# A change to a kernel

A Trainium2 kernel in raw Bass. Each change is traced through the code before it is run; then its result is given, and at the end why.

## The inputs

From the reference program:

~~~python
D_MODEL = 1024
BATCH = 1
SEQ = 512
DEPTH = 1
ATTN_HEADS = 8
HEAD_DIM = 64
ATTN_WIDTH = ATTN_HEADS * HEAD_DIM
CONV_WIDTH = D_MODEL - ATTN_WIDTH
CONV_KERNEL = 31
D_FF = 2816
FFN_KERNEL = 3
BLOCK_Q = 128
IN_WIDTH = 3 * ATTN_WIDTH + 2 * CONV_WIDTH
EPS = 1e-6
MIX_WIDTH = D_MODEL
HG_HEADS = 4
HG_DK = 128
HG_DV = 128
HG_KEY_WIDTH = HG_HEADS * HG_DK
HG_VAL_WIDTH = HG_HEADS * HG_DV
HG_CHUNK = 64
ATT_HEADS = 8
ATT_KV_HEADS = 2
ATT_GROUP = ATT_HEADS // ATT_KV_HEADS
ATT_HD = 64
ATT_Q_WIDTH = ATT_HEADS * ATT_HD
ATT_KV_WIDTH = ATT_KV_HEADS * ATT_HD
WINDOW = 128
ATT_BLOCK = 128
HG_COLS = 2 * HG_KEY_WIDTH + 2 * HG_VAL_WIDTH
ATT_COLS = ATT_Q_WIDTH + 2 * ATT_KV_WIDTH
IN_COLS = HG_COLS + ATT_COLS
CONV_W = 3
_drawn_inputs = setup_inputs
def setup_inputs(seed=0):
    out = dict(first_inputs(seed))
    for name, value in second_inputs(seed + 1).items():
        if name != "x":
            out[name + "_2"] = value
    return out
def setup_inputs(seed=0):
    import zlib
    import numpy as np
    out = dict(_drawn_inputs(seed))
    spreads = {}
    factors = {'norm1_g': 3.983,
     'q_norm_g': 8.0,
     'k_norm_g': 8.0,
     'conv_dw_b': 4.268,
     'conv_ln_g': 5.813,
     'conv_ln_b': 8.0,
     'norm2_g': 4.181,
     'ffn_dw_b': 8.0,
     'norm_mix_w_2': 3.323,
     'b_attn_2': 47.008,
     'hg_norm_w_2': 18.988,
     'sinks_2': 64.0,
     'norm_ffn_w_2': 12.406,
     'conv_b_2': 17.893,
     'final_norm_w_2': 22.957}
    for name, (base, spread) in spreads.items():
        noise = np.random.default_rng([zlib.crc32(name.encode()), seed]).standard_normal(out[name].shape)
        drawn = base * np.exp(spread * noise) if base else spread * noise
        out[name] = __import__('jax').numpy.asarray(drawn.astype(out[name].dtype))
    for name, factor in factors.items():
        out[name] = (out[name] * factor).astype(out[name].dtype)
    return out
~~~

## The kernel

This version passes the check below. Parts that the changes do not touch are left out, as marked.

~~~python
from contextlib import ExitStack
import concourse.bass as bass
from concourse import mybir
ALU = mybir.AluOpType
ACT = mybir.ActivationFunctionType
F32 = mybir.dt.float32
F32R = mybir.dt.float32r
I32 = mybir.dt.int32
AX = mybir.AxisListType
P = 128
SEQ = 512
TT = SEQ // P
DM = 1024
KD = DM // P
DFF = 2816
KF = DFF // P
NUP = KF // 2
EPS = 1e-6
CK = 31
CT = 4
PAD = CK - 1
NEG = -1e30
U_IN, U_OUT, U_UP, U_DOWN = 0, 20, 28, 72
U_IN2, U_OUT2, U_UP2, U_DOWN2, U_END = 94, 116, 124, 168, 190
C_N1, C_N2, C_NM, C_NF = 0, 8, 16, 24
C_CB, C_LG, C_LB, C_LL, C_HG = 32, 36, 40, 44, 52
# ... lines 27 to 35 stand in the diff
STATS = (0, 1, 4, 11, 14)
OUT_TILES = ((0, 0, 5), (1, 0, 6), (2, 0, 7), (3, 0, 0), (0, 1, 1), (1, 1, 2), (2, 1, 3), (3, 1, 4))
ZOFF = (0, 640, 1024, 512)
ZLEN = (512, 384, 256, 128)
ZW = 1280
# ... lines 41 to 45 left out
):
    with ExitStack() as ctx:
        def sb(name, shape, dt=F32, stack=ctx):
            return stack.enter_context(nc.sbuf_tensor(name, shape, dt))
        def sem(name):
            return ctx.enter_context(nc.semaphore(name))
        xT = sb("xT", [P, KD, SEQ])
        h_hi = sb("h_hi", [P, KD, SEQ], F32R)
        h_lo = sb("h_lo", [P, KD, SEQ], F32R)
# ... lines 55 to 58 left out
        ones = sb("ones", [P, P])
        par = sb("par", [P, 4, P])
        small = sb("small", [P, 64])
        stat, rstd, ss0, mhalf = (small[:, 4 * n:4 * n + 4] for n in range(4))
        sinkb, gq8 = small[:, 16:24], small[:, 24:25]
        sq = sb("sq", [P, 2, SEQ])
        diag = sb("diag", [P, TT, P])
        htmp = sb("htmp", [P, 2, SEQ])
        rbs = sb("rbs", [P, SEQ])
        with ExitStack() as early:
            glu = sb("glu", [P, CT, PAD + SEQ + 2], stack=early)
            cy = sb("cy", [P, CT, SEQ], stack=early)
            qk = sb("qk", [P, 8, SEQ], stack=early)
            vtok = sb("vtok", [P, TT, SEQ], stack=early)
            sel = sb("sel", [P, 8, 16], stack=early)
            selT = sb("selT", [16, 8, P], stack=early)
            nvar = sb("nvar", [16, 3, SEQ], stack=early)
            lnone = sb("lnone", [P, P], stack=early)
            nmask = sb("nmask", [P, P], stack=early)
            nmask2 = sb("nmask2", [P, 2, P], F32R, stack=early)
            identr = sb("identr", [P, P], F32R, stack=early)
            ntri_f = sb("ntri_f", [P, P], stack=early)
            ntri = sb("ntri", [P, P], F32R, stack=early)
            nones = sb("nones", [P, P], F32R, stack=early)
            with ExitStack() as start:
# ... lines 84 to 92 stand in the diff
            m_hi = sb("m_hi", [P, 4, SEQ], F32R, stack=mid)
            m_lo = sb("m_lo", [P, 4, SEQ], F32R, stack=mid)
            kT = sb("kT", [P, 2, SEQ], stack=mid)
            vT = sb("vT", [P, SEQ], stack=mid)
            vt2 = sb("vt2", [P, TT, P], stack=mid)
# ... lines 98 to 101 left out
            vh = sb("vh", [P, TT, SEQ], stack=mid)
# ... lines 103 to 106 left out
            with ExitStack() as sliding:
# ... lines 108 to 121 left out
        ps = ctx.enter_context(nc.psum_tensor("ps", [P, 8, SEQ], F32))
        s_raw = [sem(f"s_raw{n}") for n in range(2)]
        s_hi = sem("s_hi")
        s_lo = sem("s_lo")
        s_used = sem("s_used")
# ... lines 127 to 138 left out
        s_par = sem("s_par")
# ... lines 140 to 142 left out
        s_x = sem("s_x")
        s_sq = sem("s_sq")
        s_acc = sem("s_acc")
        s_stat = sem("s_stat")
# ... lines 147 to 149 left out
        s_rb = sem("s_rb")
# ... lines 151 to 154 left out
        s_hlo = sem("s_hlo")
        s_take = sem("s_take")
        s_glu = sem("s_glu")
        s_tap = sem("s_tap")
        s_qsq = sem("s_qsq")
        s_qst = sem("s_qst")
        s_qv = sem("s_qv")
        s_qr = sem("s_qr")
        s_qb = sem("s_qb")
        s_qn = sem("s_qn")
        s_vt = sem("s_vt")
        s_vc = sem("s_vc")
        s_z = sem("s_z")
        s_ab = sem("s_ab")
        s_l = sem("s_l")
        s_sp = sem("s_sp")
        s_spl = sem("s_spl")
        s_tail = sem("s_tail")
        s_w = sem("s_w")
# ... lines 174 to 180 stand in the diff
        s_ls = sem("s_ls")
        s_clo = sem("s_clo")
        s_out = sem("s_out")
        s_t0 = sem("s_t0")
# ... lines 185 to 232 left out
        s_fin = sem("s_fin")
        s_fin2 = sem("s_fin2")
        s_st = sem("s_st")
        def halves(t, m):
# ... lines 237 to 242 stand in the diff
        def unit_raw(u, down):
            pair = w_raw[:, (u // 2) % 2, :]
            if down:
                return pair.rearrange("p (c n) -> p c n", c=2)[:, u % 2, :]
# ... lines 247 to 254 left out
        def _(sp):
            def pair(p, src, at=None, first=False):
                slot = p % 2 if at is None else at
                if not first:
                    sp.wait_ge(s_lo, 2 * p - 2)
# ... lines 260 to 262 left out
                return w[0].rearrange("(k p) n -> p k n", p=P)[:, :, bass.ds(c0, 2 * P)]
            def rows(w, k0):
                return w[0].rearrange("(k p) n -> p k n", p=P)[:, bass.ds(k0, 2), :]
            for t in range(TT):
# ... lines 267 to 273 stand in the diff
            for r0, a in ((C_N2, norm2_g), (C_NM, norm_mix_w_2), (C_NF, norm_ffn_w_2),
                          (C_CB, conv_dw_b), (C_LG, conv_ln_g), (C_LB, conv_ln_b), (C_LL, lb_logits_2),
                          (C_HG, hg_norm_w_2), (C_FB, ffn_dw_b), (C_FB2, conv_b_2), (C_BA, b_attn_2),
                          (C_FN, final_norm_w_2.rearrange("(l n) -> l n", l=1))):
                row(0, r0, a.rearrange("l (c p) -> (l c) p", p=P))
            for r0, a in ((C_QG, q_norm_g), (C_KG, k_norm_g)):
                row(0, r0, a, 0)
                row(0, r0, a, 64)
            for t, a in ((1, ffn_dw_w), (2, conv_w_2), (3, conv_dw_w)):
                row(t, 0, a.rearrange("l k (c p) -> (l k c) p", p=P))
            pair(1, cols(w_in, in_cols[1]), first=True)
            sp.dma_start(sinkb[:], sinks_2.to_broadcast([P, 8])).then_inc(s_sink, 16)
            for n in range(2, len(in_cols)):
                pair(n, cols(w_in, in_cols[n]))
            for n in range(4):
                pair(U_OUT // 2 + n, cols(w_out, 256 * n))
# ... lines 290 to 312 left out
        def _(pool):
# ... lines 314 to 337 left out
            def rest(at, i=0):
                pool.wait_ge(s_hi, at + 4 * i + 1)
                down = is_down(at)
                pool.tensor_tensor(unit_view(w_lo, at, down), unit_raw(at, down),
                                   unit_view(w_hi, at, down).bitcast(F32), ALU.subtract).then_inc(s_lo, 1)
# ... lines 343 to 353 left out
            pool.wait_ge(s_lo, 2)
            rests(U_IN + 2, 2)
            pool.memset(selT[:], 1.0).then_inc(s_const, 1)
            pool.wait_ge(s_const, 14)
            pool.affine_select(out=selT[:], in_=selT[:], compare_op=ALU.is_ge, fill=0.0, base=0,
                               pattern=[[P, 8], [1, P]], channel_multiplier=-64).then_inc(s_const, 1)
            pool.wait_ge(s_const, 15)
            pool.affine_select(out=selT[:], in_=selT[:], compare_op=ALU.is_ge, fill=0.0, base=63,
# ... lines 362 to 395 stand in the diff
                    pool.wait_ge(s_acc, 5 * (n - 1) + m - 1)
                pool.tensor_tensor(htmp[:, 0, :], htmp[:, 0, :], sq[:, m % 2, :], ALU.add).then_inc(s_acc, 1)
            def projected(n, u0):
# ... lines 399 to 402 left out
            projected(1, U_OUT + 4)
# ... lines 404 to 412 left out
            pool.wait_ge(s_used, U_IN2)
            steps = [s_gc, 0]
            def link(ins):
                steps[1] += 1
                ins.then_inc(s_gc, 1)
                pool.wait_ge(s_gc, steps[1])
# ... lines 419 to 461 left out
        def _(act):
            def table(n):
                act.add_instruction(mybir.InstLoadActFuncSet(name=nc.get_next_instruction_name(),
                                                             act_func_set_id=n, ins=[], outs=[]))
            def lead(at, i=0):
                act.wait_ge(s_raw[(at // 2) % 2], 16 * (at // 4 + 1) + 16 * i)
                if at >= 4:
                    act.wait_ge(s_used, at + 4 * i - 3)
                down = is_down(at)
                act.activation(unit_view(w_hi, at, down), unit_raw(at, down), ACT.Copy).then_inc(s_hi, 1)
# ... lines 472 to 475 left out
            for half in range(2):
                act.wait_ge(s_xr, 2 * TT - 1 + half)
                act.activation(xT[:, 4 * half:4 * half + 4, (TT - 1) * P:], chunks(ps[:, 2 + half, :]),
                               ACT.Copy).then_inc(s_xTa, 1)
            act.wait_ge(s_par, 1)
            for k in range(KD):
# ... lines 482 to 484 left out
                act.activation(h_hi[:, k, :], ps[:, 4 + k % 4, :], ACT.Copy,
                               scale=par[:, 0, C_N1 + k:C_N1 + k + 1]).then_inc(s_hhi, 1)
            lead(2)
            lead(3)
            def norm_hi(n):
                for k in range(KD):
                    act.wait_ge(s_ht, k + 1)
                    act.activation(h_hi[:, k, :], htmp[:, k % 2, :], ACT.Copy).then_inc(s_hhi, 1)
            def gain_hi(n, gcol):
                act.wait_ge(s_x, 8 * n)
                for k in range(KD):
                    act.activation(h_hi[:, k, :], xT[:, k, :], ACT.Copy,
                                   scale=par[:, 0, gcol + k:gcol + k + 1]).then_inc(s_hhi, 1)
            for i in range(2):
                for c in range(4):
                    u = 4 * i + c
                    act.wait_ge(s_used, u + 1)
                    if c < 2:
                        act.activation(cy[:, 2 * i + c, :], ps[:, c, :], ACT.Sigmoid).then_inc(s_take, 1)
# ... lines 504 to 566 stand in the diff
                    act.wait_ge(s_stat, STATS[n])
                else:
                    act.wait_ge(s_acc, 5 * (n - 1) + m - 2)
                act.activation(sq[:, m % 2, :] if m else htmp[:, 0, :], xT[:, m, :], ACT.Square).then_inc(s_sq, 1)
            def projected(n, u0, gcol):
                for m in range(KD - 1):
                    lead(u0 + m)
# ... lines 574 to 576 left out
                lead(u0 + KD - 1)
            projected(1, U_OUT + 4, C_N2)
            def ffn(lay, u0, wcol, bcol):
                def quad(i, leads, wait=True):
                    j0 = KF * lay + 2 * i
                    def tap0(c):
                        act.activation(cv[:, c, :], ps[:, c, :], ACT.Identity,
                                       scale=par[:, 1 + lay, bass.ds(2 * KF + 2 * i + c, 1)],
                                       bias=par[:, 0, bass.ds(bcol + 2 * i + c, 1)]).then_inc(s_t0, 1)
                    def silu(c):
                        act.wait_ge(s_conv, j0 + c + 1)
                        act.activation(cv[:, c, :], cv[:, c, :], ACT.Silu).then_inc(s_silu, 1)
                    def hi(c):
                        act.wait_ge(s_gv, j0 + c + 1)
                        act.activation(a_hi[:, bass.ds(2 * i + c, 1), :].rearrange("p a n -> p (a n)"),
                                       cv[:, c, :], ACT.Copy).then_inc(s_ahi, 1)
                    for c in range(4):
                        act.wait_ge(s_used, u0 + 4 * i + c + 1)
# ... lines 595 to 630 left out
            def bias(c):
# ... lines 632 to 748 left out
            for n in range(1, 8, 2):
                t, half, bank = OUT_TILES[n]
# ... lines 751 to 753 left out
        def _(dve):
            counts = {}
            def link(ins, s, base=0):
                counts[s] = counts.get(s, base) + 1
                ins.then_inc(s, 1)
                dve.wait_ge(s, counts[s])
# ... lines 760 to 799 left out
            dve.tensor_copy(nmask2[:], nmask[:, None, :].to_broadcast([P, 2, P])).then_inc(s_cdve, 1)
            for t, n in enumerate(PROWS):
                c = KD if t == 0 else 0
                dve.wait_ge(s_pp, len(PROWS))
                dve.tensor_copy(par[:, t, c:n], ps[:, 3, t * P + c:t * P + n]).then_inc(s_par, 1)
            dve.wait_ge(s_par, 5)
            dve.tensor_scalar(gq8[:], par[:, 0, C_QG:C_QG + 1], 0.125, None, ALU.mult).then_inc(s_cdve, 1)
            def spread(n):
                dve.wait_ge(s_rstd, n)
                dve.tensor_tensor(diag[:], ident[:, None, :].to_broadcast([P, TT, P]),
                                  rstd[:, :, None].to_broadcast([P, TT, P]), ALU.mult).then_inc(s_diag, 1)
            def variance(src, div):
                dve.tensor_scalar(stat[:], src, 1.0 / div, EPS, ALU.mult, ALU.add).then_inc(s_var, 1)
            def normalize(n, rb_n, gcol, bank):
                def rest(k):
                    dve.wait_ge(s_hhi, KD * n + k + 1)
                    dve.tensor_tensor(h_lo[:, k, :], htmp[:, k % 2, :], h_hi[:, k, :].bitcast(F32),
                                      ALU.subtract).then_inc(s_hlo, 1)
                dve.wait_ge(s_rb, rb_n)
                for k in range(KD):
                    if k >= 2:
                        dve.wait_ge(s_hlo, KD * n + k - 1)
                    dve.scalar_tensor_tensor(htmp[:, k % 2, :], xT[:, k, :], par[:, 0, gcol + k:gcol + k + 1],
                                             ps[:, bank, :], ALU.mult, ALU.mult).then_inc(s_ht, 1)
                    if k >= 1:
                        rest(k - 1)
                rest(KD - 1)
            def gain_lo(n, gcol):
                for k in range(KD):
# ... lines 829 to 887 stand in the diff
            def norm(n, rb_n, gcol):
                dve.wait_ge(s_stat, STATS[n] + 3)
                variance(ps[:, 4, 0:TT], DM)
                if gcol is not None:
                    spread(rb_n)
                    normalize(n, rb_n, gcol, 5)
            def norm_later(n, rb_n, gcol, lay):
                gain_lo(n, gcol)
                dve.wait_ge(s_stat, STATS[n] + 3)
                variance(ps[:, 4, 0:TT], DM)
                spread(rb_n)
                if lay:
                    dve.wait_ge(s_scaled, 4 * NUP)
                dve.wait_ge(s_rb, rb_n)
# ... lines 902 to 906 left out
            def ffn(lay):
                def quad(i):
                    j0 = KF * lay + 2 * i
                    def scaled(c):
                        dve.wait_ge(s_used, (U_UP2 if lay else U_UP) + 4 * i + c + 1)
# ... lines 912 to 959 left out
            def maxima(n):
                g = n % 2
                p, w = sm[:, n % 2], smx[:, n % 2]
                lo = P if n < 2 else 0
# ... lines 964 to 1104 left out
            for n in range(0, 8, 2):
                t, half, bank = OUT_TILES[n]
# ... lines 1107 to 1110 left out
        def _(pe):
            def unit_mms(bank, at, k, first, last, hi=h_hi, lo=h_lo, used=False):
                whi, wlo = (unit_view(w, at, False)[:, k, :] for w in (w_hi, w_lo))
                pe.matmul(ps[:, bank, :], whi, hi[:, k, :], start=first, stop=False, skip_group_check=True)
                pe.matmul(ps[:, bank, :], whi, lo[:, k, :], start=False, stop=False, skip_group_check=True)
                mm = pe.matmul(ps[:, bank, :], wlo, hi[:, k, :], start=False, stop=last, skip_group_check=True)
                if used:
                    mm.then_inc(s_used, 1)
            def unit(at, bank, i=0, order=range(KD)):
                pe.wait_ge(s_lo, at + 4 * i + 1)
                for n, k in enumerate(order):
                    unit_mms(bank, at, k, n == 0, n == KD - 1, used=(n == KD - 1))
# ... lines 1123 to 1151 left out
            def scaled_transposes(m):
                if m == 3:
                    pe.wait_ge(s_par, 1)
                if m >= 4:
                    pe.wait_ge(s_hlo, m - 3)
# ... lines 1157 to 1163 left out
            def spread(n, bank):
                pe.wait_ge(s_diag, n)
                pe.matmul(ps[:, bank, :], ones[:], diag[:].rearrange("p t n -> p (t n)"),
                          start=True, stop=True, skip_group_check=True).then_inc(s_rb, 1)
            pe.wait_ge(s_lo, 1)
            for k in range(KD):
                pe.wait_ge(s_hlo, k + 1)
                for c in range(2):
                    if k == 0 and c == 1:
                        pe.wait_ge(s_lo, 2)
                    unit_mms(c, U_IN + c, k, k == 0, k == KD - 1, used=(k == KD - 1))
                if k < 4:
                    scaled_transposes(k + 4)
            pe.wait_ge(s_xTa, 2)
            pe.wait_ge(s_prow, 16 * NPROW)
            for t, n in enumerate(PROWS):
                pe.transpose(ps[:, 3, t * P:t * P + n], prow[0:n, t, :], ident[0:n, 0:n]).then_inc(s_pp, 1)
# ... lines 1181 to 1190 stand in the diff
                        rhs = w[:, :, k * P:(k + 1) * P]
                        mm = pe.matmul(ps[:, t, :].rearrange("p (s n) -> p s n", n=P), a[:, k, t * P:(t + 1) * P], rhs,
# ... lines 1193 to 1225 stand in the diff
                    for b2 in range(b, 4):
                        o = ZOFF[b] + P * (b2 - b)
                        for part in (sp_hi, sp_lo):
                            mm = pe.matmul(zps(h)[:, o:o + ZLEN[b2]], (ntri if b2 == b else nones)[:],
# ... lines 1230 to 1280 stand in the diff
                    sums(4, htmp[:, 0, :], True, False)
# ... lines 1282 to 1298 stand in the diff
                pair_first(u0, n, (0, 1), {3: lambda: stream_sums(n, 7)})
                pe.wait_ge(s_lo, u0 + 3)
                for k in range(KD):
                    if k == 4:
                        spread(rb_n, 5)
                    unit_mms(2, u0 + 2, k, k == 0, k == KD - 1, used=(k == KD - 1))
                unit(u0 + 3, 3)
                with pe.Fori(1, NUP) as i:
                    for c in range(4):
                        pe.wait_ge(s_conv if c < 2 else s_gv, KF * lay + 2 * i + c % 2 - 1)
                        unit(u0 + c, c, i)
            def down(lay, u0, n, m_done, between=lambda: None):
                def product(at, k, m, first=False):
                    hi, lo = (a[:, bass.ds(k, 1), :].rearrange("p a n -> p (a n)") for a in (a_hi, a_lo))
                    whi, wlo = (unit_view(w, at, True) for w in (w_hi, w_lo))
                    for w, a, st in ((whi, hi, first), (whi, lo, False), (wlo, hi, False)):
                        mm = pe.matmul(ps[:, (m + 4) % 8, :], w[:, m * P:(m + 1) * P], a, start=st, stop=False,
                                       skip_group_check=True)
                    return mm
                def ktile(at, k, i=0, first=False):
                    pe.wait_ge(s_lo, at + 4 * i + 1)
# ... lines 1320 to 1380 left out
            def sliding_outputs(n):
                b, g = n // 2, n % 2
                pe.wait_ge(s_pT, n + 1 if n < 2 else 2 * n)
                first = 1 if n < 2 else 0
# ... lines 1385 to 1550 left out
~~~

## The check

Each version is built for the chip and then run in the instruction-level simulator with its race detector on. The run must end, and the outputs must be finite and agree with the reference within bounds. A version can fail by a data race, a semaphore race, a deadlock, NaN or inf, wrong values, a read of memory that it has not written, or a refusal by the build. The simulator fills memory that was never written with NaN and refuses most reads of bytes that still belong to an earlier tile.

## Change 1, to the kernel above

~~~diff
--- before.py
+++ after.py
@@ -27,9 +27,10 @@
 C_FB, C_FB2, C_QG, C_KG, C_BA, C_FN = 53, 75, 97, 98, 99, 105
 PROWS = (113, 66, 66, 124)
 NPROW = 19
-OUT_BANK = (0, 1, 2, 7, 0, 1, 2, 3)
+OUT_BANK = (0, 1, 2, 3, 6, 7, 0, 1)
 AH = 8
-LN_STEPS = 14
+GROUPS = ((0, 4, 1, 5), (2, 6, 3, 7))
+QK_TILE = {8: 0, 9: 1, 10: 4, 11: 5, 16: 2, 17: 3, 18: 6, 19: 7}
 GC = 27
 FILL = (1, 3, 5, 7, 12, 17, 22, 27)
 FILL_K = (4, 4) * 4 + (2, 2, 1, 2, 1) * 4
@@ -84,9 +85,7 @@
                 xtok = sb("xtok", [P, TT, DM], stack=start)
                 xs = sb("xs", [P, TT, DM], stack=start)
                 prow = sb("prow", [P, 4, P], stack=start)
-            with ExitStack() as projecting:
-                sqk = sb("sqk", [P, 8, SEQ], stack=projecting)
-            zl = sb("zl", [P, 3, ZW], stack=early)
+            zl = sb("zl", [P, 4, ZW], stack=early)
             sp_hi = sb("sp_hi", [P, 2, ZW], F32R, stack=early)
             sp_lo = sb("sp_lo", [P, 2, ZW], F32R, stack=early)
         with ExitStack() as mid:
@@ -174,7 +173,8 @@
         s_pv = sem("s_pv")
         s_mhi = sem("s_mhi")
         s_mlo = sem("s_mlo")
-        s_ln = sem("s_ln")
+        s_chi = sem("s_chi")
+        s_lsq = sem("s_lsq")
         s_mean = sem("s_mean")
         s_lc = sem("s_lc")
         s_ly = sem("s_ly")
@@ -237,6 +237,8 @@
             return t.rearrange("p (n two m) -> p n two m", two=2, m=m)
         def chunks(t):
             return t.rearrange("p (c n) -> p c n", n=P)
+        def sqk(n):
+            return (sq if n < 2 else htmp)[:, n % 2, :]
         def zps(h):
             b = 3 * (h % 2)
             return ps[:, b:b + 3, :].rearrange("p b n -> p (b n)")[:, 0:ZW]
@@ -267,7 +269,7 @@
                 sp.dma_start(xtok[:, t, :], x[0, t * P:(t + 1) * P, :]).then_inc(s_xin[t], 16)
             sp.dma_start(prow[C_N1:C_N1 + KD, 0, :], norm1_g.rearrange("l (c p) -> (l c) p", p=P)).then_inc(s_g1, 16)
             A0, B0, V0 = 1536, 2048, 1024
-            in_cols = [B0, A0, B0 + 256, A0 + 256, 0, 256, 512, 768, V0, V0 + 256]
+            in_cols = [B0, A0, B0 + 256, A0 + 256, 0, 512, V0, V0 + 256, 256, 768]
             pair(0, cols(w_in, in_cols[0]), first=True)
             def row(t, r0, src, c0=0):
                 sp.dma_start(prow[r0:r0 + src.shape[0], t, c0:c0 + src.shape[1]], src).then_inc(s_prow, 16)
@@ -362,34 +364,7 @@
                                pattern=[[-P, 8], [-1, P]], channel_multiplier=64).then_inc(s_const, 1)
             rests(U_IN + 4, 16)
             rests(U_OUT, 4)
-            n_ln = [0]
-            def step(ins):
-                n_ln[0] += 1
-                ins.then_inc(s_ln, 1)
-                pool.wait_ge(s_ln, n_ln[0])
-            total, row = sq[:, 0, :], sq[:, 1, :]
-            pool.wait_ge(s_tap, 4 * CK)
-            step(pool.tensor_tensor(total, cy[:, 0, :], cy[:, 1, :], ALU.add))
-            for c in (2, 3):
-                step(pool.tensor_tensor(total, total, cy[:, c, :], ALU.add))
-            pool.wait_ge(s_lc, 1)
-            for c in range(CT):
-                pool.tensor_tensor(cy[:, c, :], cy[:, c, :], row, ALU.subtract).then_inc(s_ln, 1)
-                n_ln[0] += 1
-            pool.wait_ge(s_ln, n_ln[0])
-            step(pool.tensor_tensor(total, cy[:, 0, :], cy[:, 0, :], ALU.mult))
-            for c in range(1, CT):
-                step(pool.tensor_tensor(htmp[:, c % 2, :], cy[:, c, :], cy[:, c, :], ALU.mult))
-                step(pool.tensor_tensor(total, total, htmp[:, c % 2, :], ALU.add))
-            assert n_ln[0] == LN_STEPS
             inverse_root(1)
-            pool.wait_ge(s_lc, 2)
-            for c in range(CT):
-                pool.tensor_tensor(cy[:, c, :], cy[:, c, :], row, ALU.mult).then_inc(s_ly, 1)
-            for c in range(CT):
-                pool.wait_ge(s_mhi, 2 + c + 1)
-                pool.tensor_tensor(h_lo[:, CT + c, :], cy[:, c, :], h_hi[:, CT + c, :].bitcast(F32),
-                                   ALU.subtract).then_inc(s_clo, 1)
             def add_squares(n, m):
                 pool.wait_ge(s_sq, 8 * (n - 1) + m + 1)
                 if m > 1:
@@ -504,63 +479,96 @@
                     else:
                         act.activation(glu[:, 2 * i + c - 2, PAD:PAD + SEQ], ps[:, c, :], ACT.Copy).then_inc(s_take, 1)
                     lead(u + 4)
-            act.wait_ge(s_par, 5)
-            for u in range(8, 16):
+            def take_qk(u, bank):
                 act.wait_ge(s_used, u + 1)
-                act.activation(qk[:, u - 8, :], ps[:, u % 4, :], ACT.Copy).then_inc(s_take, 1)
-                lead(u + 4)
-                act.wait_ge(s_take, u + 1)
-                act.activation(sqk[:, u - 8, :], qk[:, u - 8, :], ACT.Square).then_inc(s_qsq, 1)
+                act.activation(qk[:, QK_TILE[u], :], ps[:, bank, :], ACT.Copy).then_inc(s_take, 1)
+            def square_qk(u, n):
+                act.wait_ge(s_take, n)
+                act.activation(sqk(u % 4), qk[:, QK_TILE[u], :], ACT.Square).then_inc(s_qsq, 1)
+            def scale_root(g):
+                act.wait_ge(s_qv, 5 * g + 1)
+                act.activation(nvar[:, 1, :], nvar[:, 0, :], ACT.Ln).then_inc(s_qr, 1)
+                act.wait_ge(s_qr, 2 * g + 1)
+                act.activation(nvar[:, 1, :], nvar[:, 1, :], ACT.Exp, scale=-0.5).then_inc(s_qr, 1)
             def value(t):
                 if t < TT - 1:
                     act.wait_ge(s_vt, t + 1)
                 else:
-                    act.wait_ge(s_used, 20)
+                    act.wait_ge(s_used, 16)
                 act.activation(vtok[:, t, :], ps[:, t, :], ACT.Copy).then_inc(s_vc, 1)
-            value(0)
-            value(1)
+            def front(h):
+                z = zl[:, h % 4, :]
+                act.wait_ge(s_z, h + 1)
+                if h >= 4:
+                    act.wait_ge(s_pv, (h - 4) // 2 + 1)
+                act.activation(z, zps(h), ACT.Abs).then_inc(s_ab, 1)
+                act.wait_ge(s_ab, 2 * h + 1)
+                act.activation(z, z, ACT.Exp, scale=-1.0).then_inc(s_ab, 1)
+                act.wait_ge(s_ab, 2 * h + 2)
+                act.activation(z, z, ACT.Ln, bias=1.0).then_inc(s_l, 1)
+            def weights(h):
+                act.wait_ge(s_tail, h + 1)
+                act.activation(zl[:, h % 4, :], zps(h), ACT.Exp).then_inc(s_w, 1)
+            def attended_hi(p):
+                act.wait_ge(s_pv, p + 1)
+                act.activation(h_hi[:, p, :], ps[:, 7, :], ACT.Copy).then_inc(s_mhi, 1)
+            for u in range(8, 12):
+                take_qk(u, u % 4)
+                lead(u + 4)
+                square_qk(u, u + 1)
             table(6)
-            act.wait_ge(s_qv, 1)
-            act.activation(nvar[:, 1, :], nvar[:, 0, :], ACT.Ln).then_inc(s_qr, 1)
-            act.wait_ge(s_qr, 1)
-            act.activation(nvar[:, 1, :], nvar[:, 1, :], ACT.Exp, scale=-0.5).then_inc(s_qr, 1)
-            value(2)
-            value(3)
-            for u in range(U_OUT, U_OUT + 4):
-                lead(u)
-            for s in range(AH + 3):
-                if s >= 3 and (s - 3) % 2 == 1:
-                    j = (s - 3) // 2
-                    act.wait_ge(s_pv, 2 * j + 2)
-                    act.activation(h_hi[:, j, :], ps[:, 6, :], ACT.Copy).then_inc(s_mhi, 1)
-                if s == 2:
-                    act.wait_ge(s_mean, 1)
-                    act.activation(sq[:, 1, :], ps[:, 7, :], ACT.Copy).then_inc(s_lc, 1)
-                if s == 6:
-                    act.wait_ge(s_rb, 1)
-                    act.activation(sq[:, 1, :], ps[:, 7, :], ACT.Copy).then_inc(s_lc, 1)
-                if s < AH:
-                    z = zl[:, s % 3, :]
-                    act.wait_ge(s_z, s + 1)
-                    if s >= 3:
-                        act.wait_ge(s_pv, s - 2)
-                    act.activation(z, zps(s), ACT.Abs).then_inc(s_ab, 1)
-                    act.wait_ge(s_ab, 2 * s + 1)
-                    act.activation(z, z, ACT.Exp, scale=-1.0).then_inc(s_ab, 1)
-                    act.wait_ge(s_ab, 2 * s + 2)
-                    act.activation(z, z, ACT.Ln, bias=1.0).then_inc(s_l, 1)
-                if 1 <= s <= AH:
-                    act.wait_ge(s_tail, s)
-                    act.activation(zl[:, (s - 1) % 3, :], zps(s - 1), ACT.Exp).then_inc(s_w, 1)
-                if s == 7:
-                    for c in range(CT):
-                        act.wait_ge(s_ly, c + 1)
-                        act.activation(cy[:, c, :], cy[:, c, :], ACT.Silu, scale=par[:, 0, C_LG + c:C_LG + c + 1],
-                                       bias=par[:, 0, C_LB + c:C_LB + c + 1]).then_inc(s_ls, 1)
-                    for c in range(CT):
-                        act.wait_ge(s_ls, c + 1)
-                        act.activation(h_hi[:, CT + c, :], cy[:, c, :], ACT.Copy).then_inc(s_mhi, 1)
-                    table(6)
+            scale_root(0)
+            for t in range(TT):
+                value(t)
+            lead(16)
+            lead(17)
+            front(0)
+            front(1)
+            lead(18)
+            lead(19)
+            take_qk(16, 7)
+            act.wait_ge(s_qst, 1)
+            square_qk(16, 13)
+            weights(0)
+            take_qk(17, 6)
+            square_qk(17, 14)
+            weights(1)
+            front(2)
+            front(3)
+            take_qk(18, 7)
+            square_qk(18, 15)
+            take_qk(19, 6)
+            square_qk(19, 16)
+            weights(2)
+            lead(20)
+            lead(21)
+            scale_root(1)
+            weights(3)
+            attended_hi(0)
+            front(4)
+            front(5)
+            attended_hi(1)
+            weights(4)
+            weights(5)
+            front(6)
+            front(7)
+            act.wait_ge(s_qst, 2)
+            for c in range(CT):
+                act.wait_ge(s_lc, c + 1)
+                act.activation(sqk(c), cy[:, c, :], ACT.Square).then_inc(s_lsq, 1)
+            attended_hi(2)
+            lead(22)
+            weights(6)
+            lead(23)
+            weights(7)
+            for c in range(CT):
+                act.wait_ge(s_ly, c + 1)
+                act.activation(cy[:, c, :], cy[:, c, :], ACT.Silu, scale=par[:, 0, C_LG + c:C_LG + c + 1],
+                               bias=par[:, 0, C_LB + c:C_LB + c + 1]).then_inc(s_ls, 1)
+            attended_hi(3)
+            for c in range(CT):
+                act.wait_ge(s_ls, c + 1)
+                act.activation(h_hi[:, CT + c, :], cy[:, c, :], ACT.Copy).then_inc(s_chi, 1)
             def squares(n, m):
                 act.wait_ge(s_x, 8 * (n - 1) + m + 1)
                 if m < 3:
@@ -829,59 +837,102 @@
                     dve.wait_ge(s_hhi, KD * n + k + 1)
                     dve.scalar_tensor_tensor(h_lo[:, k, :], xT[:, k, :], par[:, 0, gcol + k:gcol + k + 1],
                                              h_hi[:, k, :].bitcast(F32), ALU.mult, ALU.subtract).then_inc(s_hlo, 1)
-            for i in range(2):
-                dve.wait_ge(s_take, 8 * i // 2 + 4)
+            def gate(i):
+                dve.wait_ge(s_take, 4 * i + 4)
                 for c in range(2):
                     j = 2 * i + c
                     dve.tensor_tensor(glu[:, j, PAD:PAD + SEQ], glu[:, j, PAD:PAD + SEQ], cy[:, j, :],
                                       ALU.mult).then_inc(s_glu, 1)
                 dve.wait_ge(s_glu, 2 * i + 2)
-                t0 = 2 * CK * i
-                for c in range(2):
-                    j = 2 * i + c
-                    dve.tensor_scalar(ps[:, 6 + c, :], glu[:, j, 0:SEQ], par[:, 3, j:j + 1],
+            def tap(i, n, c):
+                j = 2 * i + c
+                total = ps[:, 6 + c, :] if i == 0 else cy[:, j, :]
+                if n == 0:
+                    dve.tensor_scalar(total, glu[:, j, 0:SEQ], par[:, 3, j:j + 1],
                                       par[:, 0, C_CB + j:C_CB + j + 1], ALU.mult, ALU.add).then_inc(s_tap, 1)
-                for n in range(1, CK):
+                    return
+                dve.wait_ge(s_tap, 2 * CK * i + 2 * n + c - 1)
+                dve.scalar_tensor_tensor(cy[:, j, :] if n == PAD else total, glu[:, j, n:n + SEQ],
+                                         par[:, 3, 4 * n + j:4 * n + j + 1], total,
+                                         ALU.mult, ALU.add).then_inc(s_tap, 1)
+            def taps(i, n0, n1):
+                for n in range(n0, n1):
                     for c in range(2):
-                        j = 2 * i + c
-                        dve.wait_ge(s_tap, t0 + 2 * n + c - 1)
-                        dve.scalar_tensor_tensor(
-                            cy[:, j, :] if n == PAD else ps[:, 6 + c, :], glu[:, j, n:n + SEQ],
-                            par[:, 3, 4 * n + j:4 * n + j + 1], ps[:, 6 + c, :],
-                            ALU.mult, ALU.add).then_inc(s_tap, 1)
-            dve.wait_ge(s_qst, 1)
-            link(dve.tensor_scalar(nvar[:, 0, :], ps[0:16, 4, :], 1.0 / 64, EPS, ALU.mult, ALU.add), s_qv)
-            dve.wait_ge(s_qr, 2)
-            link(dve.tensor_tensor(nvar[:, 2, :], nvar[:, 1, :], nvar[:, 1, :], ALU.mult), s_qv)
-            link(dve.tensor_tensor(nvar[:, 2, :], nvar[:, 2, :], nvar[:, 0, :], ALU.mult), s_qv)
-            link(dve.tensor_scalar(nvar[:, 2, :], nvar[:, 2, :], -0.5, 1.5, ALU.mult, ALU.add), s_qv)
-            link(dve.tensor_tensor(nvar[:, 1, :], nvar[:, 1, :], nvar[:, 2, :], ALU.mult), s_qv)
+                        tap(i, n, c)
+            def scale_variance(g):
+                dve.wait_ge(s_qst, g + 1)
+                link(dve.tensor_scalar(nvar[:, 0, :], ps[0:16, 4 + 2 * g, :], 1.0 / 64, EPS, ALU.mult, ALU.add), s_qv)
+            def scale_refine(g):
+                dve.wait_ge(s_qr, 2 * g + 2)
+                link(dve.tensor_tensor(nvar[:, 2, :], nvar[:, 1, :], nvar[:, 1, :], ALU.mult), s_qv)
+                link(dve.tensor_tensor(nvar[:, 2, :], nvar[:, 2, :], nvar[:, 0, :], ALU.mult), s_qv)
+                link(dve.tensor_scalar(nvar[:, 2, :], nvar[:, 2, :], -0.5, 1.5, ALU.mult, ALU.add), s_qv)
+                link(dve.tensor_tensor(nvar[:, 1, :], nvar[:, 1, :], nvar[:, 2, :], ALU.mult), s_qv)
+            def scale_qk(n):
+                g, j = n // 4, GROUPS[n // 4][n % 4]
+                w = gq8[:, 0:1] if j < 4 else par[:, 0, C_KG:C_KG + 1]
+                dve.wait_ge(s_qb, n + 1)
+                dve.scalar_tensor_tensor(qk[:, j, :], qk[:, j, :], w, ps[:, 4 + 2 * g + n % 2, :],
+                                         ALU.mult, ALU.mult).then_inc(s_qn, 1)
+            def head(h):
+                z = zl[:, h % 4, :]
+                dve.wait_ge(s_l, h + 1)
+                link(dve.scalar_tensor_tensor(z, zps(h), 0.0, z, ALU.max, ALU.add), s_sp)
+                if h >= 2:
+                    dve.wait_ge(s_tail, h - 1)
+                link(dve.tensor_copy(sp_hi[:, h % 2, :], z), s_sp)
+                dve.tensor_tensor(sp_lo[:, h % 2, :], z, sp_hi[:, h % 2, :].bitcast(F32),
+                                  ALU.subtract).then_inc(s_spl, 1)
+            def attended_lo(p):
+                dve.wait_ge(s_mhi, p + 1)
+                dve.tensor_tensor(h_lo[:, p, :], ps[:, 7, :], h_hi[:, p, :].bitcast(F32),
+                                  ALU.subtract).then_inc(s_mlo, 1)
+            gate(0)
+            taps(0, 0, CK)
+            gate(1)
+            scale_variance(0)
+            taps(1, 0, 1)
+            scale_refine(0)
+            taps(1, 1, 4)
             dve.wait_ge(s_cdve, 5)
-            for j in range(8):
-                g = gq8[:, 0:1] if j < 4 else par[:, 0, C_KG:C_KG + 1]
-                dve.wait_ge(s_qb, j + 1)
-                dve.scalar_tensor_tensor(qk[:, j, :], qk[:, j, :], g, ps[:, 4 + j % 4, :],
-                                         ALU.mult, ALU.mult).then_inc(s_qn, 1)
-            for s in range(AH + 3):
-                if s >= 3 and (s - 3) % 2 == 1:
-                    j = (s - 3) // 2
-                    dve.wait_ge(s_mhi, j + 1 + (CT if j >= 2 else 0))
-                    dve.tensor_tensor(h_lo[:, j, :], ps[:, 6, :], h_hi[:, j, :].bitcast(F32),
-                                      ALU.subtract).then_inc(s_mlo, 1)
-                if s == 4:
-                    dve.wait_ge(s_stat, 1)
-                    variance(ps[:, 7, 0:TT], CT * P)
-                if s < AH:
-                    z = zl[:, s % 3, :]
-                    dve.wait_ge(s_l, s + 1)
-                    link(dve.scalar_tensor_tensor(z, zps(s), 0.0, z, ALU.max, ALU.add), s_sp)
-                    if s >= 2:
-                        dve.wait_ge(s_tail, s - 1)
-                    link(dve.tensor_copy(sp_hi[:, s % 2, :], z), s_sp)
-                    dve.tensor_tensor(sp_lo[:, s % 2, :], z, sp_hi[:, s % 2, :].bitcast(F32),
-                                      ALU.subtract).then_inc(s_spl, 1)
-                if s == 4:
-                    spread(1)
+            for n in range(4):
+                scale_qk(n)
+            taps(1, 4, 14)
+            head(0)
+            head(1)
+            taps(1, 14, 23)
+            head(2)
+            head(3)
+            taps(1, 23, 26)
+            scale_variance(1)
+            taps(1, 26, 27)
+            scale_refine(1)
+            scale_qk(4)
+            attended_lo(0)
+            scale_qk(5)
+            scale_qk(6)
+            scale_qk(7)
+            taps(1, 27, CK)
+            head(4)
+            head(5)
+            dve.wait_ge(s_mean, 1)
+            for c in range(CT):
+                dve.tensor_tensor(cy[:, c, :], cy[:, c, :], ps[:, 6, :], ALU.subtract).then_inc(s_lc, 1)
+            attended_lo(1)
+            head(6)
+            head(7)
+            attended_lo(2)
+            dve.wait_ge(s_stat, 1)
+            variance(ps[:, 6, 0:TT], CT * P)
+            spread(1)
+            dve.wait_ge(s_rb, 1)
+            for c in range(CT):
+                dve.tensor_tensor(cy[:, c, :], cy[:, c, :], ps[:, 6, :], ALU.mult).then_inc(s_ly, 1)
+            attended_lo(3)
+            for c in range(CT):
+                dve.wait_ge(s_chi, c + 1)
+                dve.tensor_tensor(h_lo[:, CT + c, :], cy[:, c, :], h_hi[:, CT + c, :].bitcast(F32),
+                                  ALU.subtract).then_inc(s_clo, 1)
             def residual(m, bank, sem, value):
                 dve.wait_ge(sem, value)
                 dve.tensor_tensor(xT[:, m, :], xT[:, m, :], ps[:, bank, :], ALU.add).then_inc(s_x, 1)
@@ -1181,10 +1232,9 @@
             unit(U_IN + 2, 2)
             pe.wait_ge(s_par, 5)
             unit(U_IN + 3, 3)
-            with pe.Fori(1, 4) as i:
-                for c in range(4):
-                    pe.wait_ge(s_take, 4 * i + c - 3)
-                    unit(U_IN + c, c, i)
+            for u in range(4, 12):
+                pe.wait_ge(s_take, u - 3)
+                unit(U_IN + u, u % 4)
             def values(t, done, ks=range(KD)):
                 for k in ks:
                     for n, (a, w) in enumerate(((h_hi, w_hi), (h_lo, w_hi), (h_hi, w_lo))):
@@ -1193,33 +1243,31 @@
                                        start=(k == 0 and n == 0), stop=(k == KD - 1 and n == 2), skip_group_check=True)
                 if ks[-1] == KD - 1:
                     mm.then_inc(done, 1) if t < TT - 1 else mm.then_inc(s_used, 4)
-            pe.wait_ge(s_hlo, KD)
-            for j in range(8):
-                pe.wait_ge(s_qsq, j + 1)
-                mm = pe.matmul(ps[0:16, 4, :], sel[:, j, :], sqk[:, j, :], start=(j == 0), stop=(j == 7))
-            mm.then_inc(s_qst, 1)
-            pe.wait_ge(s_lo, 20)
-            for t in range(TT):
-                pe.wait_ge(s_take, 12 + t + 1)
-                values(t, s_vt)
-            pe.wait_ge(s_qv, 5)
-            for j in range(8):
-                if j >= 4:
-                    pe.wait_ge(s_qn, j - 3)
-                pe.matmul(ps[:, 4 + j % 4, :], selT[:, j, :], nvar[:, 1, :], start=True, stop=True).then_inc(s_qb, 1)
-            pe.wait_ge(s_qn, 8)
-            pe.wait_ge(s_vc, 4)
-            def scores(h):
-                j, lo = h // 2, 64 * (h % 2)
-                if h >= 2:
-                    pe.wait_ge(s_w, h - 1)
+            def statistics(g, bank):
+                for n, u in enumerate(range(8 + 8 * g, 12 + 8 * g)):
+                    pe.wait_ge(s_qsq, 4 * g + n + 1)
+                    mm = pe.matmul(ps[0:16, bank, :], sel[:, QK_TILE[u], :], sqk(n), start=(n == 0), stop=(n == 3))
+                mm.then_inc(s_qst, 1)
+            def spread_scale(n):
+                g, j = n // 4, GROUPS[n // 4][n % 4]
+                pe.wait_ge(s_qv, 5 * g + 5)
+                if n % 4 >= 2:
+                    pe.wait_ge(s_qn, n - 1)
+                pe.matmul(ps[:, 4 + 2 * g + n % 2, :], selT[:, j, :], nvar[:, 1, :], start=True, stop=True).then_inc(s_qb, 1)
+            def scores(heads):
+                for h in heads:
+                    if h >= 2:
+                        pe.wait_ge(s_w, h - 1)
                 for b in range(4):
-                    pe.matmul(zps(h)[:, ZOFF[b]:ZOFF[b] + ZLEN[b]], qk[lo:lo + 64, 4 + j, b * P:(b + 1) * P],
-                                   qk[lo:lo + 64, j, b * P:SEQ], start=(b != 3), stop=False, skip_group_check=True)
-                for at, n in ((0, 1), (ZOFF[3], 2), (ZOFF[2], 1)):
-                    mm = pe.matmul(zps(h)[:, at:at + n * P], identr[:], nmask2[:, 0:n, :].rearrange("p a n -> p (a n)"),
-                                   start=False, stop=False, skip_group_check=True)
-                mm.then_inc(s_z, 1)
+                    for h in heads:
+                        j, lo = h // 2, 64 * (h % 2)
+                        pe.matmul(zps(h)[:, ZOFF[b]:ZOFF[b] + ZLEN[b]], qk[lo:lo + 64, 4 + j, b * P:(b + 1) * P],
+                                  qk[lo:lo + 64, j, b * P:SEQ], start=(b != 3), stop=False, skip_group_check=True)
+                for h in heads:
+                    for at, n in ((0, 1), (ZOFF[3], 2), (ZOFF[2], 1)):
+                        mm = pe.matmul(zps(h)[:, at:at + n * P], identr[:], nmask2[:, 0:n, :].rearrange("p a n -> p (a n)"),
+                                       start=False, stop=False, skip_group_check=True)
+                    mm.then_inc(s_z, 1)
             def tails(h):
                 pe.wait_ge(s_spl, h + 1)
                 for b in range(4):
@@ -1230,51 +1278,96 @@
                                            part[:, h % 2, ZOFF[b2]:ZOFF[b2] + ZLEN[b2]],
                                            start=False, stop=False, skip_group_check=True)
                 mm.then_inc(s_tail, 1)
-            def outputs(h):
-                j, lo = h // 2, 64 * (h % 2)
-                pe.wait_ge(s_w, h + 1)
-                if h >= 2 and h % 2 == 0:
-                    pe.wait_ge(s_mlo, j)
+            def outputs(p):
+                pe.wait_ge(s_w, 2 * p + 2)
+                if p:
+                    pe.wait_ge(s_mlo, p)
                 for b in range(4):
-                    mm = pe.matmul(ps[lo:lo + 64, 6, b * P:SEQ], vtok[:, b, h * 64:(h + 1) * 64],
-                                   zl[:, h % 3, ZOFF[b]:ZOFF[b] + ZLEN[b]], start=(b == 0), stop=(b == 3),
-                                   skip_group_check=True)
+                    for h in (2 * p, 2 * p + 1):
+                        lo = 64 * (h % 2)
+                        mm = pe.matmul(ps[lo:lo + 64, 7, b * P:SEQ], vtok[:, b, h * 64:(h + 1) * 64],
+                                       zl[:, h % 4, ZOFF[b]:ZOFF[b] + ZLEN[b]], start=(b == 0), stop=(b == 3),
+                                       skip_group_check=True)
                 mm.then_inc(s_pv, 1)
             def sums(bank, src, start, done):
                 for t in range(TT):
                     mm = pe.matmul(ps[:, bank, t:t + 1], src[:, t * P:(t + 1) * P], ones[:, 0:1],
                                    start=(start and t == 0), stop=done, skip_group_check=True)
                 mm.then_inc(s_stat, 1)
-            def convolution_part(m):
+            def part(u, bank, ks):
+                pe.wait_ge(s_lo, U_IN + u + 1)
+                for k in ks:
+                    unit_mms(bank, U_IN + u, k, k == 0, k == KD - 1, used=(k == KD - 1))
+            def mix(m, ks, first, last):
                 pe.wait_ge(s_lo, U_OUT + m + 1)
-                for k in range(4, KD):
-                    unit_mms(OUT_BANK[m], U_OUT + m, k, k == 4, False)
+                for k in ks:
+                    unit_mms(OUT_BANK[m], U_OUT + m, k, first and k == ks[0], last and k == ks[-1],
+                             used=(last and k == ks[-1]))
+            statistics(0, 4)
+            pe.wait_ge(s_lo, 16)
+            for t in range(TT):
+                pe.wait_ge(s_take, 8 + t + 1)
+                values(t, s_vt)
+                if t == 1:
+                    for n in range(4):
+                        spread_scale(n)
+            pe.wait_ge(s_qn, 4)
+            pe.wait_ge(s_vc, 4)
             pe.wait_ge(s_cdve, 4)
-            for s in range(AH + 2):
-                if s < AH:
-                    scores(s)
-                if s == 1:
-                    pe.wait_ge(s_ln, 3)
-                    pe.matmul(ps[:, 7, :], lnone[:], sq[:, 0, :], start=True, stop=True,
-                              skip_group_check=True).then_inc(s_mean, 1)
-                if s == 5:
-                    spread(1, 7)
-                if 1 <= s <= AH:
-                    tails(s - 1)
-                if s == 3:
-                    pe.wait_ge(s_ln, LN_STEPS)
-                    sums(7, sq[:, 0, :], True, True)
-                if s == 9:
-                    convolution_part(2)
-                if s >= 2:
-                    outputs(s - 2)
-                if s == 8:
-                    pe.wait_ge(s_w, 7)
-                    pe.wait_ge(s_clo, CT)
-                    convolution_part(0)
-                    convolution_part(1)
-                if s == 9:
-                    convolution_part(3)
+            scores((0, 1))
+            pe.wait_ge(s_tap, 2 * CK)
+            part(16, 7, range(8))
+            part(17, 6, range(4))
+            tails(0)
+            part(17, 6, range(4, 8))
+            tails(1)
+            pe.wait_ge(s_take, 13)
+            part(18, 7, range(2))
+            scores((2, 3))
+            part(18, 7, range(2, 8))
+            pe.wait_ge(s_take, 14)
+            part(19, 6, range(8))
+            tails(2)
+            pe.wait_ge(s_take, 16)
+            statistics(1, 6)
+            tails(3)
+            outputs(0)
+            spread_scale(4)
+            pe.wait_ge(s_mlo, 1)
+            spread_scale(5)
+            pe.wait_ge(s_qn, 6)
+            scores((4, 5))
+            spread_scale(6)
+            spread_scale(7)
+            pe.wait_ge(s_qn, 8)
+            outputs(1)
+            pe.wait_ge(s_tap, 4 * CK)
+            for c in range(CT):
+                mm = pe.matmul(ps[:, 6, :], lnone[:], cy[:, c, :], start=(c == 0), stop=(c == CT - 1))
+            mm.then_inc(s_mean, 1)
+            tails(4)
+            tails(5)
+            scores((6,))
+            scores((7,))
+            outputs(2)
+            tails(6)
+            pe.wait_ge(s_lsq, CT)
+            for c in range(CT):
+                for t in range(TT):
+                    mm = pe.matmul(ps[:, 6, t:t + 1], sqk(c)[:, t * P:(t + 1) * P], ones[:, 0:1],
+                                   start=(c == 0 and t == 0), stop=(c == CT - 1), skip_group_check=True)
+            mm.then_inc(s_stat, 1)
+            tails(7)
+            pe.wait_ge(s_w, 7)
+            pe.wait_ge(s_mlo, 3)
+            for m in range(3):
+                mix(m, range(3), True, False)
+            spread(1, 6)
+            outputs(3)
+            mix(3, range(3), True, False)
+            pe.wait_ge(s_mlo, 4)
+            for m in range(4):
+                mix(m, range(3, 4), False, False)
             def stream_sums(n, m):
                 if m == 5:
                     pe.wait_ge(s_acc, 5 * n)
@@ -1282,17 +1375,18 @@
                 else:
                     pe.wait_ge(s_sq, 8 * (n - 1) + m + 1)
                     sums(4, sq[:, m % 2, :], False, m == KD - 1)
-            pe.wait_ge(s_w, AH)
-            pe.wait_ge(s_mlo, 4)
-            for m in range(KD):
-                if m >= 4:
-                    pe.wait_ge(s_x, m - 3)
-                pe.wait_ge(s_lo, U_OUT + m + 1)
-                order = (0, 1, 2, 3) if m < 4 else (4, 5, 6, 7, 0, 1, 2, 3)
-                for k in order:
-                    if m == KD - 1 and k == 1:
-                        stream_sums(1, 5)
-                    unit_mms(OUT_BANK[m], U_OUT + m, k, m >= 4 and k == 4, k == 3, used=(k == 3))
+            pe.wait_ge(s_clo, CT)
+            for m in range(4):
+                mix(m, range(4, KD), False, True)
+            for m in range(4, KD):
+                if m >= 6:
+                    pe.wait_ge(s_x, m - 5)
+                if m < KD - 1:
+                    mix(m, range(KD), True, True)
+                else:
+                    mix(m, range(1), True, False)
+                    stream_sums(1, 5)
+                    mix(m, range(1, KD), False, True)
             stream_sums(1, 6)
             def ffn(lay, u0, n, rb_n):
                 pe.wait_ge(s_x, 16 * lay + 8)
~~~

### Trace

1. Hunks in order.
- Constants: `OUT_BANK` changes to (0,1,2,3,6,7,0,1); `LN_STEPS` goes; `GROUPS` and `QK_TILE` arrive.
- SBUF: `sqk` tile removed, `zl` grows from 3 to 4 slots.
- Semaphores: `s_ln` out, `s_chi` and `s_lsq` in.
- Helper `sqk(n)`: aliases `sq`/`htmp`.
- SP: `in_cols` reordered.
- Pool: layer-norm work and the `s_clo` subtractions removed.
- ACT: q/k, values, heads, squares, Silu and `s_chi` in a hand order.
- DVE: taps split into pieces, second half in `cy`; heads, mean removal, scaling, `s_clo`.
- PE: unrolled units, split statistics and scales, paired scores and outputs, split `mix`.

2. Space. Early tiles grow by 5120 bytes over the old `zl`, `sp_hi`, `sp_lo` stack. Outer printed tiles: 49152 (`xT`, `h_hi`, `h_lo`) plus 15104 (`ones` through `rbs`). Lines 55 to 58 are left out; the views imply three 16384-byte weight tiles and a 512-byte identity, 49664. Early: 8704+8192+16384+8192+512+4096+6144+512+512+1024+4×512 = 56320. Then 20480+10240+10240 = 40960. The total is 211200. The Trainium skill's SBUF page gives about 208 KiB usable. It fits by about 1,600 bytes on that inferred size.

3. Column order. `in_cols[4]=0` gives units 8, 9 as q tiles 0, 1; `in_cols[5]=512` gives units 10, 11 as `qk` 4, 5; V pairs are units 12 to 15; 256 and 768 are units 16 to 19, `qk` 2, 3, 6, 7. `QK_TILE` agrees. `values` reads four weight slots; units 12 to 15 fill slots 0 to 3 as 16 to 19 did. `values` raises `s_used` from 12 to 16, which `value(3)` awaits, and `lead(16)` needs 13.

4. Does `sqk` overwrite live bytes? Units 8 to 11 fill `sqk(0..3)`; `statistics(0, 4)` reads them and gives `s_qst` 1. `act.wait_ge(s_qst, 1)` precedes `square_qk(16, 13)`; `act.wait_ge(s_qst, 2)` precedes the `cy` squares. The later `squares(1, m)` wait `s_stat` 1, raised by the last matmul over these squares.
`square_qk` counts: take of unit 8 is the ninth, of 16 the thirteenth. Both match.

5. Partial statistics. Group 0 leaves the other rows of `ps[0:16, 4, :]` as zero sums, assuming `sel` selects two columns per tile as `selT` does. Then `nvar` there is EPS, its inverse root 1000, finite, and the zero entries of `selT` discard it. The `s_qv` counts: variance 1, refine 2 to 5; then 6, and 7 to 10. `5*g+1` and `5*g+5` match. ACT rewrites `nvar[:, 1]` only after `s_qv` 6, which DVE issues after `scale_qk(3)` awaited `s_qb` 4.

6. Scale banks. n=0..3 use 4, 5, 4, 5; n=2 waits `s_qn` 1, n=3 waits 2. n=4..7 use 6, 7, 6, 7; n=6 waits `s_qn` 5, n=7 waits 6. Bank 7 before n=5 holds `outputs(0)`; `pe.wait_ge(s_mlo, 1)` closes that. Scores (4,5) use `qk` 2 and 6, scaled as n=4 and 5: `s_qn` 6 covers them.

7. Taps. i=0 stays in banks 6, 7 and ends in `cy`, count 62. `part(16, 7, ...)` awaits `2 * CK` = 62. For i=1, n=1, c=0 the wait is 63, the first tap of that column; n=30, c=1 waits 122, the previous tap of that column. `cy[:, 2]` is overwritten after `s_glu` 4, so the gate has read it.

8. Do paired scores break `has_written`? h=0 holds banks 0 to 2, h=1 banks 3 to 5. In each, b=1 starts at offset 640 and clears the second bank; b=3 at 512 with `start=False` then overwrites. The two row tiles write different banks, which the PSUM page requires.
In `outputs(p)` both heads write bank 7, at partitions 0 and 64. `start=(b == 0)` clears by quadrant, so the two do not clear each other, and different column tiles may share a bank.

9. `zl` slots. `front(4)` overwrites slot 0 after `s_pv` 1, given by `outputs(0)` over heads 0 and 1; `front(6)` awaits 2. `head(h)` awaits `s_tail` h-1 before replacing `sp_hi`. `weights(h)` awaits `s_tail` h+1, which follows `s_spl`, so DVE has read z.

10. Deadlock, with PE as the spine. `part(16)` needs `lead(16)`, before `front(0)` on ACT. `tails(0)` needs `head(0)`, fed by `front(0)`. ACT's `take_qk(16, 7)` needs `s_used` 17, issued before `tails(0)`. `weights(0)` precedes `take_qk(17, 6)`, but PE passes `tails(0)` without that take. `scores((2, 3))` needs `s_w` 2; `weights(1)` needs `tails(1)`, already issued. `tails(2)` needs `front(2)`, which precedes `take_qk(18)`. `statistics(1)` needs `square_qk(19)`, before `weights(2)`.
Middle: `spread_scale(4)` needs `scale_root(1)`, reached after `weights(2)` and leads 20, 21 (`s_used` 17, 18). `s_mlo` 1 needs `weights(3)`, then `attended_hi(0)`, both fed.

11. End of the chain. DVE heads 4, 5 come after the taps, PE's mean before `tails(4)`: no crossing. `scores((6,))` needs `weights(4)`, after `attended_hi(1)` (`s_pv` 2, issued). `outputs(2)` needs `s_w` 6 and `s_mlo` 2. PE waits `s_lsq` after `tails(6)`; ACT reaches it after `front(7)`, DVE's `s_lc` before `head(6)`. Then `s_stat` 1, variance, Pool's `inverse_root(1)` after `rests(U_OUT, 4)`, which needs `lead(23)`; ACT passes it after `weights(6)`. `spread(1, 6)`, `s_rb`, `s_ly`, Silu, `attended_hi(3)` (from `outputs(3)`), `s_chi`, `s_clo`: each producer stands free. The body of `inverse_root` is left out; its call is unchanged.

12. Bank 6 life: mean; four DVE subtractions; squares, which wait `s_lsq` and hence those reads; variance read; spread after `s_diag`; multiply; `mix(4)` after `s_clo`. The square sums start only at c=0, t=0; later columns find clear bits. Every handover is awaited.

13. `h_hi`/`h_lo` and mixing. `attended_hi(0)` overwrites `h_hi[:, 0]` after `s_pv` 1, later on PE than all projections; matmuls complete in order by the TensorE page. `mix(0..2)` take k 0 to 2 after `s_mlo` 3 and `s_w` 7, banks 0 to 2 then being free. `mix(3)` uses bank 3 after `outputs(3)` awaited `s_w` 8. m=4, 5 use banks 6, 7, both read out by `s_clo` and `s_mlo` 4. m=6 returns to bank 0 after `s_x` 1, m=7 to bank 1 after `s_x` 2. The residual call for these banks is left out; `OUT_BANK` is the shared table. Units finish in order, so `s_used` stays true.

14. Removed waits. `pe.wait_ge(s_hlo, KD)` was already met by the first loop. ACT's `s_par` 5 is implied through unit 3's wait. The second `table(6)` followed Silu; now every Exp and Ln precedes Silu. `lnone` was reached through Pool's `s_ln`; its writer is left out, but PE has `s_lo` of 20 and `s_tap` of 124, long after setup.

15. Weighing. No fault was met. The riskiest new access is bank 7 shared by projections, attended pairs and scales, closed by `pe.wait_ge(s_mlo, 1)` and `pe.wait_ge(s_qn, 8)`. The remaining doubt lies in the tight SBUF sum and left-out users of `OUT_BANK`. The forecast is a pass.

Verdict before the run: it passes the check (chance of passing: 84 in 100).

### Result

The version passed the check. It also gave the right result on a Trainium2 chip.

## Why change 1 passed

A near version deadlocked:

~~~text
DeadlockException: Deadlock detected!
simulate(): machine quiescent with 24 timeline(s) still parked — deadlock:
  core 0 I-102: parked on SemWait { wait: SyncWait { sync_type: semaphore, id: 103, ant_name: Some("s_lo"), wait_mode: sem_ge_imm, wait_value: Some(24), wait_reg: None }, receive_overhead_ns: 0 }
  core 0 I-2355: parked on SemWait { wait: SyncWait { sync_type: semaphore, id: 144, ant_name: Some("s_qb"), wait_mode: sem_ge_imm, wait_value: Some(5), wait_reg: None }, receive_overhead_ns: 7 }
[cut]
~~~

From that version to this one:

~~~diff
--- before.py
+++ after.py
@@ -909,6 +909,6 @@
             scale_refine(1)
             scale_qk(4)
+            attended_lo(0)
             scale_qk(5)
-            attended_lo(0)
             scale_qk(6)
             scale_qk(7)
@@ -1333,6 +1333,6 @@
             tails(3)
             outputs(0)
+            spread_scale(4)
             pe.wait_ge(s_mlo, 1)
-            spread_scale(4)
             spread_scale(5)
             pe.wait_ge(s_qn, 6)
~~~

The tightest place is bank 7 between pairs. `outputs(0)` leaves the attended pair there, `spread_scale(5)` overwrites it (4+2+1 = 7), and `attended_lo(0)` must read it in between. `pe.wait_ge(s_mlo, 1)` keeps that order.

That wait is safe only if the Vector queue can reach `attended_lo(0)`. Before it stands `scale_qk(4)`, which waits `s_qb` 5, the increment of `spread_scale(4)`. Here `spread_scale(4)` precedes the wait on PE. It writes bank 6, whose statistics `scale_variance(1)` has read by `s_qv` 10. On DVE `attended_lo(0)` precedes `scale_qk(5)`, whose spread PE issues only after the wait.

The near version put PE's wait before `spread_scale(4)`, and `attended_lo(0)` after both `scale_qk(4)` and `scale_qk(5)`. PE waited for `s_mlo` 1, DVE for `s_qb` 5. I-2355, parked on `s_qb` at 5, fits `scale_qk(4)`. The PE side is cut from the message; I-102 on `s_lo` 24 is likely downstream. Moving only one of the two lines is not run, but by the code either alone still deadlocks.

The rule comes from the code: each queue halts at its wait, so two queues must not each hold the other's increment behind one.

The trace in hindsight. Step 6 decided most: it found the bank 7 handover and its line, `pe.wait_ge(s_mlo, 1)`. Step 10 is incomplete at exactly the near version's fault: "`s_mlo` 1 needs `weights(3)`, then `attended_hi(0)`, both fed" leaves out `attended_lo(0)`, which stands behind `scale_qk(4)` and thus behind `s_qb` 5. `spread_scale(4)` before the wait closes that, and the trace never says so. Step 2 rested on guessed tiles in left-out lines, step 5 on the contents of `sel`, step 11 on the body of `inverse_root`, step 13 on the unseen residual call. The pass settles space and values as doubts; the chip run also gave the right result.

To carry over. When a reordering lets two engines hand a PSUM bank back and forth, list for each wait every earlier wait on the queue that must raise it, and check that none needs an increment placed behind the first wait.
